# A change to a kernel

A Trainium2 kernel in raw Bass. Each change is traced through the code before it is run; then its result is given, and at the end why.

## The inputs

From the reference program:

~~~python
D_MODEL = 1024
BATCH = 1
SEQ = 512
DEPTH = 2
CTX_LEN = 256
GRID_W = 64
HEAD_DIM = 64
D_MIX = D_MODEL
GROUP_W = D_MIX // 4
Q_BLOCK = 128
ROPE_THETA = 10000.0
NORM_EPS = 1e-6
D_FF = 2816
MLA_HEADS = 4
MLA_Q_RANK = 256
MLA_KV_RANK = 128
MLA_NOPE = 64
MLA_ROPE = 32
MLA_V = 64
RWKV_HEADS = 4
RWKV_N = 64
RWKV_W_LORA = 32
RWKV_A_LORA = 32
RWKV_G_LORA = 64
RWKV_LNX_EPS = 64e-5
NA_HEADS = 4
NA_WIN_R = 8
NA_WIN_C = 16
GQA_Q_HEADS = 4
GQA_KV_HEADS = 2
MLA_COLS = MLA_Q_RANK + MLA_KV_RANK + MLA_ROPE
RWKV_COLS = 3 * GROUP_W + 2 * RWKV_W_LORA + 2 * RWKV_A_LORA + RWKV_G_LORA
NA_COLS = 3 * GROUP_W
GQA_COLS = (GQA_Q_HEADS + 2 * GQA_KV_HEADS) * HEAD_DIM
N_IN_COLS = MLA_COLS + RWKV_COLS + NA_COLS + GQA_COLS
MIX_SPLITS = [MLA_COLS, MLA_COLS + RWKV_COLS, MLA_COLS + RWKV_COLS + NA_COLS]
kernel_name = 'hybrid_parallel_group_diffusion_trunk'
~~~

## The kernel

This version passes the check below. Parts that the changes do not touch are left out, as marked.

~~~python
from contextlib import ExitStack
import numpy as np
import concourse.bass as bass
from concourse import mybir
F32 = mybir.dt.float32
F32R = mybir.dt.float32r
ACT = mybir.ActivationFunctionType
ALU = mybir.AluOpType
AXX = mybir.AxisListType.X
P = 128
D_MODEL, SEQ, CTX, DEPTH, D_FF = 1024, 512, 256, 2, 2816
GRID_W, HEAD = 64, 64
KD = D_MODEL // P
NT = SEQ + CTX
# ... lines 15 to 18 left out
NFH = NF // 2
NTT = NT // P
LT_TILES = SEQ // P
N_MOD = 9 * KD
# ... lines 23 to 26 left out
G_DECAY = float(np.exp(-0.5))
# ... lines 28 to 30 left out
COLS = {}
# ... lines 32 to 35 left out
    COLS[_name] = (_n, _n + _w)
    _n += _w
NCOL = _n
CONSTS = ["ident", "ones", "ones64", "rot_g", "rot_m", "sel_kr", "ident2"]
class Signal:
    def __init__(self, sem, first=0):
        self.sem, self.base = sem, first
    def at(self, n):
        return self.base + n
    def phase_end(self, n):
        self.base += n
def build_trunk(nc, A):
    with ExitStack() as ctx:
# ... lines 49 to 53 left out
        R_T = R_W + 6 * NFH * P * 4
        arena_size = nc.sbuf_usable_end - start
        ctx.enter_context(nc.sbuf_tensor("arena", [P, (arena_size - 64) // 4], F32))
        place = {"T": R_T}
        def at(name, shape, off, dt=F32):
            return nc.alloc_sbuf_tensor_at(name, shape, dt, offset=off)
        def tmp(name, shape, dt=F32):
            n = 4 * int(np.prod(shape[1:]))
            t = at(name, shape, place["T"], dt)
            place["T"] += (n + 31) // 32 * 32
            assert place["T"] <= start + arena_size, (name, place["T"])
            return t
        TOK = NT * 4
# ... lines 67 to 80 left out
        K_ = {n: const[:, i, :] for i, n in enumerate(CONSTS)}
        cols_all = tmp("cols", [P, DEPTH, NCOL])
        mod_all = tmp("mod", [P, DEPTH, 2, N_MOD])
        cols, mod = [cols_all[:, i, :] for i in range(DEPTH)], [mod_all[:, i, :, :] for i in range(DEPTH)]
        moda = tmp("moda", [P, 2, KD])
        small = tmp("small", [P, 16])
        c_raw = tmp("c_raw", [P, KD * 2])
        cond = tmp("cond", [P, 3, KD * 2])
        keep = tmp("keep", [P, KD])
        T0 = place["T"]
        rstd = tmp("rstd", [P, NTX])
        out_sb = [tmp(f"out_sb{i}", [P, NTX]) for i in range(2)]
        gate, glu = out_sb
# ... lines 94 to 102 stand in the diff
        ps = ctx.enter_context(nc.psum_tensor("ps", [P, 8, 512], F32))
        psf = ps[:, :, :].rearrange("p a b -> p (a b)")
        ps_slot = [psf[:, 0:NT], psf[:, 1024:1024 + NT]]
        HALF = SEQ // 2 + 2
# ... lines 107 to 114 left out
        def sem(name, first=0):
            return Signal(ctx.enter_context(nc.semaphore(name)), first)
        raw_loaded = [sem(f"raw_loaded{s}") for s in range(2)]
        hi_ready = [sem(f"w_hi_ready{s}") for s in range(2)]
        lo_ready = [sem(f"w_lo_ready{s}", 1) for s in range(2)]
        block_done = [sem(f"block_done{s}", 1) for s in range(2)]
        evacuated = [sem(f"psum_evacuated{s}", 1) for s in range(2)]
# ... lines 122 to 129 stand in the diff
        sum_ready = sem("sum_of_squares_ready")
        sq_summed, h_squared = sem("h_sq_summed"), sem("h_squared")
        ms_ready, rstd_ready, ln_done = sem("ms_ready"), sem("rstd_ready"), sem("ln_done")
        hn_hi_ready, hn_lo_ready = sem("hn_hi_ready"), sem("hn_lo_ready")
        moda_ready = sem("moda_ready")
        gate_scaled, up_scaled = sem("gate_scaled", 1), sem("up_scaled", 1)
# ... lines 136 to 138 left out
        shifted = [sem(f"out_shifted{s}", 1) for s in range(2)]
        stored = sem("out_stored")
        EPS, LN_Q64, LN_Q96, EPS_KK, EPS_LNX, FOLD, LN_HALF = 0, 1, 2, 3, 4, 5, 7
# ... lines 142 to 148 left out
        def load_block(sp, s, src, kt, use):
            sp.wait_ge(lo_ready[s].sem, lo_ready[s].at(use))
            sp.dma_start(raw[s][:, 0:kt * P], src).then_inc(raw_loaded[s].sem, 16)
# ... lines 152 to 154 left out
        def split_hi(act, s, kt, use):
            act.wait_ge(raw_loaded[s].sem, 16 * use + raw_loaded[s].at(16))
            act.wait_ge(block_done[s].sem, block_done[s].at(use))
            act.activation(w_hi[s][:, 0:kt, :].rearrange("p k n -> p (k n)"), raw[s][:, 0:kt * P],
                           ACT.Copy).then_inc(hi_ready[s].sem, 1)
        def split_lo(dve, s, kt, use):
            dve.wait_ge(hi_ready[s].sem, hi_ready[s].at(use + 1))
            dve.tensor_tensor(w_lo[s][:, 0:kt, :].rearrange("p k n -> p (k n)"), raw[s][:, 0:kt * P],
                              w_hi[s][:, 0:kt, :].rearrange("p k n -> p (k n)").bitcast(F32),
                              ALU.subtract).then_inc(lo_ready[s].sem, 1)
# ... lines 165 to 169 left out
        def product(pe, s, kt, out, mov_hi, mov_lo, nt, tile_ready=None, spans=None, before=0):
            spans = spans or ([(0, 512, 0), (512, NT, 512)] if nt == NT else [(0, 512, 0)])
            for k in range(kt):
                if tile_ready is not None:
                    pe.wait_ge(tile_ready.sem, tile_ready.at(before + k + 1))
# ... lines 175 to 179 left out
            mm.then_inc(block_done[s].sem, 1)
        def stripe_products(pe, out, moving, done):
            for k in range(KD):
                c = 32 * (k % STRIPES)
# ... lines 184 to 202 stand in the diff
                dve.tensor_tensor(mod[l][:, w, j0:j1],
                                  ps[:, bank, 2 * j0:2 * j1].rearrange("p (j w) -> p w j", w=2)[:, w, :],
                                  cols[l][:, a + j0:a + j1], ALU.add).then_inc(mod_ready.sem, 1)
            n += 2
            dve.wait_ge(mod_ready.sem, mod_ready.at(n))
            return n
        FIRST_GROUP = 4
        FIRST_LOADS = ((0, 4), (4, 8), (8, MOD_FIRST))
        def setup():
            n_setup = [0]
            with nc.Block() as block:
                @block.sync
                def _(sp):
                    sp.dma_start(c_raw[:, :], A["cT"]).then_inc(setup_loaded.sem, 16)
# ... lines 217 to 231 stand in the diff
                        pool.tensor_tensor(h_sq[:, :], h[:, k, :], h[:, k, :], ALU.mult).then_inc(h_squared.sem, 1)
                        pool.wait_ge(h_squared.sem, k)
                        pool.wait_ge(sq_summed.sem, k)
                        pool.tensor_tensor(sum_sq[:, 0:NT], sum_sq[:, 0:NT], h_sq[:, :], ALU.add).then_inc(sq_summed.sem, 1)
# ... lines 236 to 238 left out
                def _(act):
                    act.dma_start(h[:, :, :], A["xT"]).then_inc(setup_loaded.sem, 16)
                    act.dma_start(const[:, :, :], A["consts"]).then_inc(setup_loaded.sem, 16)
# ... lines 242 to 247 stand in the diff
                    dve.wait_ge(cond_step.sem, 1)
                    dve.scalar_tensor_tensor(out=cond[:, 1, :], in0=cond[:, 0, :], scalar=1.0, in1=c_raw[:, :],
                                             op0=ALU.add, op1=ALU.mult).then_inc(cond_ready.sem, 1)
                    dve.wait_ge(cond_ready.sem, 1)
                    dve.tensor_scalar(cond[:, 2, :], cond[:, 1, :], 0.5, None, ALU.mult).then_inc(cond_ready.sem, 1)
                    for g in range(MOD_FIRST // FIRST_GROUP):
                        dve.wait_ge(mod_first_ready.sem, g + 1)
                        dve.tensor_copy(mod_row_first[:, g * 512:(g + 1) * 512], ps[:, g, :]).then_inc(mod_copied.sem, 1)
                    dve.wait_ge(mod_turned.sem, MOD_FIRST // FIRST_GROUP)
                    n_setup[0] = mod_finish(dve, 0, 5, 0, MOD_FIRST, 0)
# ... lines 258 to 266 stand in the diff
                                            mod_first_ready)
                    for j in range(MOD_FIRST):
                        if j % FIRST_GROUP == 0:
                            pe.wait_ge(mod_copied.sem, j // FIRST_GROUP + 1)
                        mm = pe.matmul(ps[:, 5, 2 * j:2 * j + 2], mod_row_first[:, j * P:(j + 1) * P],
                                       small[:, FOLD:FOLD + 2], start=True, stop=True)
                        if j % FIRST_GROUP == FIRST_GROUP - 1:
                            mm.then_inc(mod_turned.sem, 1)
            setup_loaded.phase_end(80)
            mod_zeroed.phase_end(1)
            mod_copied.phase_end(MOD_FIRST // FIRST_GROUP)
            mod_turned.phase_end(MOD_FIRST // FIRST_GROUP)
# ... lines 279 to 286 stand in the diff
            a, b = COLS[gain]
            for w in range(2):
                dve.scalar_tensor_tensor(out=moda[:, w, :], in0=mod[l][:, w, (part + 1) * KD:(part + 2) * KD],
                                         scalar=1.0, in1=cols[l][:, a:b], op0=ALU.add,
# ... lines 291 to 294 left out
        def shifts_hi(act, l, part, nt, o=0):
            act.wait_ge(moda_ready.sem, moda_ready.at(2 * o + 2))
            act.activation(hn_hi[:, :, nt:nt + 2], shifts_of(l, part), ACT.Copy).then_inc(hn_hi_ready.sem, 1)
        def shifts_lo(dve, l, part, nt, o=0):
# ... lines 299 to 304 left out
        def gained_hi(act, tile, nt):
            for span, w in tokens_of(nt):
                mm = act.activation(hn_hi[:, bass.ds(tile, 1), span].rearrange("p a t -> p (a t)"),
                                    h[:, bass.ds(tile, 1), span].rearrange("p a t -> p (a t)"), ACT.Identity,
                                    scale=moda[:, w, bass.ds(tile, 1)])
# ... lines 310 to 319 left out
        def rstd_act(act, nt, half):
            act.wait_ge(ms_ready.sem, ms_ready.at(1))
            act.activation(lnv[:, 0:nt].rearrange("p (a t) -> p a t", a=2), sum_view(nt), ACT.Ln,
                           bias=small[:, EPS:EPS + 1], scale=1.0 / D_MODEL).then_inc(ln_done.sem, 1)
            act.wait_ge(ln_done.sem, ln_done.at(1))
            act.activation(rstd[:, 0:nt], lnv[:, 0:nt], ACT.Exp, scale=-0.5,
                           bias=small[:, LN_HALF:LN_HALF + 1] if half else 0.0).then_inc(rstd_ready.sem, 1)
        def sums_pe(pe, nt):
            pe.wait_ge(sum_ready.sem, sum_ready.at(3))
# ... lines 329 to 332 left out
        def sums_dve(dve, nt, half):
            dve.memset(rstd[:, nt:nt + 2 if nt == NT else nt + 4], 0.5 if half else 1.0).then_inc(sum_ready.sem, 1)
            dve.tensor_tensor(h_sq[:, 0:nt], h[:, KD - 1, 0:nt], h[:, KD - 1, 0:nt], ALU.mult).then_inc(sum_ready.sem, 1)
            dve.wait_ge(sum_ready.sem, sum_ready.at(2))
            dve.tensor_tensor(sum_sq[:, 0:nt], sum_sq[:, 0:nt], h_sq[:, 0:nt], ALU.add).then_inc(sum_ready.sem, 1)
        def gained_hi_after(act, s, tile, nt, n):
            act.wait_ge(evacuated[s].sem, n)
            gained_hi(act, tile, nt)
        def square_residual(pool, s, tile, n, summed, first=False):
            pool.wait_ge(evacuated[s].sem, n)
# ... lines 343 to 349 left out
            pool.tensor_tensor(sum_sq[:, 0:NT], sum_sq[:, 0:NT], h_sq[:, :], ALU.add).then_inc(sq_summed.sem, 1)
# ... lines 351 to 364 left out
        def add_residual(dve, s, tile, nt, part, n):
            dve.wait_ge(block_done[s].sem, n)
            for _, span, w in TWO:
# ... lines 368 to 370 left out
                mm = dve.scalar_tensor_tensor(out=hv, in0=ps_slot[s][:, span],
                                              scalar=mod_all[:, layer[0], w, bass.ds(part * KD + tile, 1)],
                                              in1=hv, op0=ALU.mult, op1=ALU.add)
            mm.then_inc(evacuated[s].sem, 1)
        def ffn(l, which, nt, following, mod_plan=None, more=True, fresh=False, nxt=None):
# ... lines 376 to 405 stand in the diff
                            step(i)
                        def load_down(i):
# ... lines 408 to 415 stand in the diff
                @block.gpsimd
                def _(pool):
                    if more:
                        square_residuals(pool, KD // 2)
                @block.scalar
                def _(act):
# ... lines 422 to 430 left out
                    def gate_up(i, half, last):
# ... lines 432 to 434 left out
                        act.wait_ge(gate_scaled.sem, i + gate_scaled.at(half * NFH + 1))
# ... lines 436 to 443 left out
                        act.activation(g_hi[:, bass.ds(i, 1), 0:nt].rearrange("p a t -> p (a t)"), glu[:, 0:nt],
                                       ACT.Copy).then_inc(g_hi_ready.sem, 1)
# ... lines 446 to 455 left out
                    for half in range(2):
# ... lines 457 to 459 left out
                        if half == 1 and nxt:
                            shifts_hi(act, nxt[0], nxt[2], nxt[3], 1)
                        with act.Fori(0, KD // 2 - 1) as i:
                            down(i, half, False)
# ... lines 464 to 471 stand in the diff
                        split_lo(dve, 0, KD, 0)
                        for k in range(KD - 1):
                            gained_lo(dve, k, nt, hn_hi_ready.at(k + 2))
                    sums_dve(dve, nt, True)
                    gained_lo(dve, KD - 1, nt, hn_hi_ready.at(KD + 1))
                    split_lo(dve, 1, KD, 0)
                    dve.wait_ge(rstd_ready.sem, rstd_ready.at(1))
# ... lines 479 to 485 stand in the diff
                        split_lo(dve, 0, nk, i + (b0 + 1))
# ... lines 487 to 492 stand in the diff
                        split_lo(dve, 1, nk, i + (b0 + 1))
                        dve.wait_ge(silu_ready.sem, i + silu_ready.at(half * NFH + 1))
                        dve.wait_ge(up_scaled.sem, i + up_scaled.at(half * NFH + 1))
                        for span, w in tokens_of(nt):
                            mm = dve.scalar_tensor_tensor(out=glu[:, span], in0=glu[:, span],
                                                          scalar=glu[:, nt + w:nt + w + 1], in1=tanh_g[:, span],
                                                          op0=ALU.add, op1=ALU.mult)
                        mm.then_inc(glu_ready.sem, 1)
                        dve.wait_ge(g_hi_ready.sem, i + g_hi_ready.at(half * NFH + 1))
# ... lines 502 to 509 stand in the diff
                            if not last:
                                split_lo(dve, s, NFH, i + (done + 1))
                            elif half == 0:
                                split_lo(dve, s, KD, PER_HALF)
                            elif s == 0 and following:
                                split_lo(dve, 0, KD, 2 * PER_HALF)
                            add_residual(dve, s, i * 2 + s, nt, part + 2, i + block_done[s].at(done + 1))
                            if half == 1 and nxt and not (last and s == 1):
                                gained_lo(dve, i * 2 + s, nxt[3], i * 2 + hn_hi_ready.at(KD + 1 + s + 2))
                    for half in range(2):
# ... lines 520 to 540 stand in the diff
                        pe.wait_ge(gate_scaled.sem, i + gate_scaled.at(half * NFH))
                        if is_first:
                            pe.wait_ge(evacuated[0].sem, evacuated[0].at(half * KD // 2))
                        product(pe, 0, KD, psf[:, 0:1024], hn_hi, hn_lo, nt, hn_lo_ready if first else None, slot_spans(nt), 1)
                        if first:
                            sums_pe(pe, nt)
                        pe.wait_ge(lo_ready[1].sem, i + lo_ready[1].at(b0 + 1))
                        pe.wait_ge(up_scaled.sem, i + up_scaled.at(half * NFH))
# ... lines 549 to 572 stand in the diff
                                pe.wait_ge(evacuated[s].sem, i + evacuated[s].at(half * KD // 2))
                                if first:
                                    pe.wait_ge((gate_scaled, up_scaled)[s].sem, (gate_scaled, up_scaled)[s].at((half + 1) * NFH))
                                product(pe, s, NFH, ps_slot[s], g_hi, g_lo, nt, g_lo_ready if first and s == 0 else None,
                                        before=half * NFH)
# ... lines 578 to 581 left out
            stream_end(2 * PER_HALF)
            for x in (gate_scaled, up_scaled, tanh_ready, silu_ready, glu_ready, g_hi_ready, g_lo_ready):
                x.phase_end(NF)
            for s in range(2):
# ... lines 586 to 606 stand in the diff
                    gained_hi(act, KD - 1, NT)
                    split_hi(act, 1, KD, 0)
                    rstd_act(act, NT, False)
                    def shift(i, s, dst):
                        act.wait_ge(evacuated[s].sem, i + evacuated[s].at(1))
# ... lines 612 to 614 left out
                        mm.then_inc(shifted[s].sem, 1)
# ... lines 616 to 622 left out
                def _(dve):
                    sums_dve(dve, NT, False)
                    gained_lo(dve, KD - 1, NT, hn_hi_ready.at(KD + 1))
                    split_lo(dve, 1, KD, 0)
                    dve.wait_ge(rstd_ready.sem, rstd_ready.at(1))
                    def scale(i, s):
                        dve.wait_ge(block_done[s].sem, i + block_done[s].at(1))
# ... lines 630 to 641 stand in the diff
                        for s in range(2):
                            pe.wait_ge(lo_ready[s].sem, i + lo_ready[s].at(1))
                            pe.wait_ge(evacuated[s].sem, i + evacuated[s].at(0))
                            product(pe, s, KD, psf[:, s * 1024:(s + 1) * 1024], hn_hi, hn_lo, NT,
# ... lines 646 to 650 left out
                        pair(i)
            norm_end()
            stream_end(pairs)
# ... lines 654 to 662 stand in the diff
                    with sp.Fori(1, pairs) as i:
                        for s in range(2):
                            load_block(sp, s, A["wout"][l, i * 2 + s], KD, i)
# ... lines 666 to 670 left out
                def _(act):
                    split_hi(act, 0, KD, 0)
                    for k in range(KD):
                        act.activation(g_hi[:, k, 0:nt], mix[:, k, 0:nt], ACT.Copy).then_inc(mix_hi_ready.sem, 1)
                        if k == 1:
# ... lines 676 to 681 stand in the diff
                            gained_hi_after(act, s, i * 2 + s, nxt[3], i + evacuated[s].at(1))
                    split_hi(act, 0, KD, pairs)
                    gained_hi_after(act, 0, KD - 2, nxt[3], evacuated[0].at(pairs))
                @block.vector
                def _(dve):
# ... lines 687 to 695 left out
                    def step(i, last):
                        for s in range(2):
                            if not last or s == 0:
                                split_lo(dve, s, KD, i + 1)
                            add_residual(dve, s, i * 2 + s, nt, 5, i + block_done[s].at(1))
                            if not (last and s == 1):
                                gained_lo(dve, i * 2 + s, nxt[3], i * 2 + hn_hi_ready.at(s + 2))
# ... lines 703 to 706 left out
                def _(pe):
                    def pair(i, first=False):
                        for s in range(2):
                            pe.wait_ge(lo_ready[s].sem, i + lo_ready[s].at(1))
# ... lines 711 to 716 stand in the diff
            stream_end(pairs)
# ... lines 718 to 723 stand in the diff
        rope = tmp("rope", [P, 4, SEQ])
        bias = tmp("bias", [P, 4, 14 * GRID_W])
        w_mla = tmp("w_mla", [P, 3 * 4 * MLA_D + 256])
# ... lines 727 to 744 left out
        def head_norms():
# ... lines 746 to 756 left out
            first = len(out)
# ... lines 758 to 762 left out
        def qkv(l):
            units, first = head_norms()
# ... lines 765 to 772 left out
            with nc.Block() as block:
# ... lines 774 to 780 left out
                def _(act):
# ... lines 782 to 789 left out
                    def rstd_of(n):
# ... lines 791 to 794 left out
                        act.activation(hln[rows, :], ps_slot[n % 2][rows, :], ACT.Ln, bias=small[rows, EPS:EPS + 1],
                                       scale=inv).then_inc(hln_done.sem, 1)
# ... lines 797 to 799 left out
                        act.activation(hrstd[rows, n % 2, :], hln[rows, :], ACT.Exp, scale=-0.5,
                                       bias=0.0 if lnc is None else small[rows, lnc:lnc + 1]).then_inc(hrstd_ready.sem, 1)
                    for gi, g in enumerate(groups):
# ... lines 803 to 807 left out
                        if gi == 0:
                            for m in range(N_PROJ):
                                act.wait_ge(proj_ready.sem, proj_ready.at(m + 1))
                                ps_proj = ps_projs[m % 2]
                                if m < 8:
                                    dst = (q_mla[m] if m < 4 else k_mla[m - 4])[0:MLA_D, :]
                                    act.activation(dst, ps_proj[0:MLA_D, :], ACT.Copy).then_inc(proj_copied.sem, 1)
                                else:
                                    act.activation(v_mla[:, 3 * (m - 8):3 * (m - 7), :].rearrange("p a b -> p (a b)"),
                                                   ps_proj, ACT.Copy).then_inc(proj_copied.sem, 1)
# ... lines 818 to 940 left out
        scores_ready, biased, max_ready, exp_ready = sem("scores_ready"), sem("scores_biased"), sem("max_ready"), sem("exp_ready")
# ... lines 942 to 948 left out
        def attention(l, nt):
# ... lines 950 to 977 left out
            with nc.Block() as block:
# ... lines 979 to 1026 left out
                def _(act):
                    for n in range(N + 3):
                        if n < N:
# ... lines 1030 to 1033 left out
                            act.activation(probs[:, n % 2, k0:NT], ps_s[n % 2][:, k0:NT], ACT.Exp,
                                           bias=stats[:, n % 4:n % 4 + 1],
                                           accum_out=stats[:, 4 + n % 4:5 + n % 4]).then_inc(exp_ready.sem, 1)
# ... lines 1037 to 1051 left out
                def _(pool):
                    pool.wait_ge(keep_ready.sem, keep_ready.at(2))
                    own = 0
                    for n in range(SHIFTED):
                        t = u[:, U_RW + n, :]
                        wide = lambda c: c.broadcast_to([P, NT])
# ... lines 1058 to 1155 left out
        def rwkv(l, nt, following):
# ... lines 1157 to 1159 left out
            slots = [psf[:, i * 1024:i * 1024 + NT] for i in range(4)]
# ... lines 1161 to 1211 left out
            with nc.Block() as block:
# ... lines 1213 to 1220 left out
                def _(act):
# ... lines 1222 to 1239 left out
                    def decays(r):
                        hp, d = ROUNDS[r]
                        before, through, rest = (f[4], f[3], f[5]) if d == 0 else (f[5], f[6], f[4])
# ... lines 1243 to 1251 left out
                        act.activation(chunk_decay[:, r % 2, :], f[3][:, CH - 1::CH], ACT.Exp,
                                       scale=-G_DECAY).then_inc(exps_out.sem, 1)
# ... lines 1254 to 1294 left out
                    for hp in range(2):
# ... lines 1296 to 1298 left out
                        link(act.activation(f[2][:, :], slots[1], ACT.Ln, bias=small[:, EPS_LNX:EPS_LNX + 1],
                                            scale=1.0 / HEAD))
# ... lines 1301 to 1452 left out
                def _(dve):
# ... lines 1454 to 1477 left out
                    for r, (hp, d) in enumerate(ROUNDS):
# ... lines 1479 to 1488 left out
                        for g in range(GROUPS):
# ... lines 1490 to 1495 left out
                            dve.tensor_tensor(x_inv[:, gs, :], x_inv[:, gs, :], eye, ALU.add).then_inc(x_ready.sem, 1)
# ... lines 1497 to 1522 left out
                        dve.tensor_tensor(trans[:, :, :].rearrange("p (t b) c -> p t b c", b=2), by_chunk(2),
                                          trans[:, :, :].rearrange("p (t b) c -> p t b c", b=2),
                                          ALU.add).then_inc(trans_ready.sem, 1)
                        dve.wait_ge(chunk_ready.sem, chunk_ready.at(2 * r + 2))
                        dve.tensor_tensor(r_eff[:, :], slots[3], ar[:, 1 + r % 2, :], ALU.add).then_inc(reff_ready.sem, 1)
                        dve.wait_ge(sadd_copied.sem, sadd_copied.at(r + 1))
                        for i, c in enumerate(ORDER[d][:-1]):
                            dve.wait_ge(state_mm.sem, state_mm.at(r * (NCH - 1) + i + 1))
                            dve.tensor_tensor(state[:, (i + 1) % 2, :], ps[:, 2 + i % 2, 0:CH], s_add[:, c, :],
                                              ALU.add).then_inc(state_ready.sem, 1)
                        dve.wait_ge(y_ready.sem, y_ready.at(r + 1))
                        dve.wait_ge(yloc_copied.sem, yloc_copied.at(r + 1))
                        if d == 0:
                            dve.tensor_tensor(y_sum[hp][:, :], slots[0], y_loc[:, :], ALU.add).then_inc(round_done.sem, 1)
                        else:
                            link(dve.tensor_tensor(y_loc[:, :], slots[0], y_loc[:, :], ALU.add))
                            dve.tensor_tensor(y_sum[hp][:, :], y_sum[hp][:, :], y_loc[:, :],
                                              ALU.add).then_inc(round_done.sem, 1)
                        dve.wait_ge(round_done.sem, round_done.at(r + 1))
                    for hp in range(2):
# ... lines 1543 to 1545 left out
                        dve.scalar_tensor_tensor(out=f[0][:, :], in0=slots[0], scalar=-1.0 / HEAD, in1=y_sum[hp][:, :],
                                                 op0=ALU.mult, op1=ALU.add).then_inc(fin_v.sem, 1)
# ... lines 1548 to 1556 left out
                        dve.tensor_tensor(mix[:, 2 + hp, :], f[0][:, :], slots[3], ALU.mult).then_inc(fin_v.sem, 1)
# ... lines 1558 to 1585 left out
                    sp.wait_ge(stored.sem, 16)
        setup()
        for l in range(DEPTH):
            last = l == DEPTH - 1
# ... lines 1590 to 1606 stand in the diff
    w = w.reshape(w.shape[:-2] + (r // P, P, c // P, P))
    n = w.ndim
    return np.ascontiguousarray(np.moveaxis(w, [n - 2, n - 3, n - 4, n - 1], [n - 4, n - 3, n - 2, n - 1]))
def blocks(w):
    t = tiles_of(w)
    return t.reshape(t.shape[:-2] + (-1,))
def layout(x, c, ctx, c_ctx, w_mod, b_mod, norm_ffn1, ffn1_w_gu, ffn1_w_down, norm_mix, w_in, w_out,
# ... lines 1614 to 1617 left out
    L = DEPTH
    f = np.float32
    def colsof(v):
        return v.reshape(L, -1, P).transpose(0, 2, 1)
    A = {}
# ... lines 1623 to 1629 stand in the diff
        gus.append(np.stack([g, up], 2).reshape(L, 2 * NF, P, D_MODEL))
    A["wgu"] = np.stack(gus, 1)
    A["wdn"] = np.stack([blocks(w.reshape(L, 2, NFH * P, D_MODEL)) for w in (ffn1_w_down, ffn2_w_down)], 1)
# ... lines 1633 to 1670 left out
def constants():
# ... lines 1672 to 1674 left out
    def rot(widths, offset=0):
        R = np.zeros((P, P))
        at = offset
        for w in widths:
            hf = w // 2
# ... lines 1680 to 1690 left out
    A = {"consts": np.ascontiguousarray(np.stack([mats[n] for n in CONSTS], 1))}
    small = np.zeros((P, 16), f)
    small[:, 0:5] = np.array([1e-6, np.log(HEAD ** -0.5), np.log(MLA_D ** -0.5), 1e-12, 64e-5])
    small[[0, 32, 64, 96], 5] = 1
    small[[1, 33, 65, 97], 6] = 1
# ... lines 1696 to 1699 left out
    def table(axes):
        c, s = [], []
        for axis, w in axes:
            hf = w // 2
# ... lines 1704 to 1719 left out
    for d in range(2):
        before = (i[:, None] < i[None, :]) if d == 0 else (i[:, None] > i[None, :])
# ... lines 1722 to 1736 left out
    A = {n: nc.dram_tensor(n, a.shape, mybir.dt.from_np(a.dtype), kind="ExternalInput").ap()
         for n, a in arrays.items()}
# ... lines 1739 to 1743 left out
~~~

## The check

Each version is built for the chip and then run in the instruction-level simulator with its race detector on. The run must end, and the outputs must be finite and agree with the reference within bounds. A version can fail by a data race, a semaphore race, a deadlock, NaN or inf, wrong values, a read of memory that it has not written, or a refusal by the build. The simulator fills memory that was never written with NaN and refuses most reads of bytes that still belong to an earlier tile. The race detector takes semaphore waits and drains, with what follows from them, as order. Queue order serves between TensorE's matmuls and transposes, except in the row-tile case below; on another engine it does not order a compute instruction's write after an earlier compute instruction's read, whatever the distance. It also counts as data races, when nothing orders them, two engines on one PSUM bank and 32-partition quadrant, reads included; two matmuls from different row tiles of one tiling mode into one bank and quadrant; and two Pool instructions in which different Q7 cores both read or both write the same 16 partitions, the cores being counted from each operand's start partition. A wait on an engine's compute instruction covers its earlier compute instructions. Most reads of SBUF or PSUM bytes last written under another tensor's name are refused, padding included.

## Change 1, to the kernel above

~~~diff
--- before.py
+++ after.py
@@ -94,9 +94,9 @@
         tanh_g = tmp("tanh_g", [P, NT])
         sum_sq = out_sb[1]
         h_sq = tmp("h_sq", [P, NT])
-        MOD_SLOTS = 3
-        mod_row = tmp("mod_row", [P, MOD_SLOTS * P])
-        w_mod = tmp("w_mod", [P, MOD_SLOTS, D_MODEL])
+        w_mod_two = at("w_mod_two", [P, D_MODEL], place["T"] - 2 * TOK)
+        w_mod = [tmp("w_mod_one", [P, D_MODEL]), w_mod_two]
+        cond_rows = tmp("cond_rows", [P, 2, D_MODEL])
         MOD_FIRST = 16
         w_mod_first = at("w_mod_first", [P, MOD_FIRST, D_MODEL], R_N)
         mod_row_first = at("mod_row_first", [P, MOD_FIRST * P], R_T - MOD_FIRST * P * 4)
@@ -122,8 +122,10 @@
         setup_loaded = sem("setup_loaded")
         cond_step, cond_ready = sem("cond_step"), sem("cond_ready")
         mod_ready = sem("mod_ready")
-        mod_loaded = [sem(f"w_mod_loaded{i}") for i in range(MOD_SLOTS)]
-        mod_used = sem("w_mod_used", 1)
+        mod_first_loaded = [sem(f"w_mod_first_loaded{i}") for i in range(3)]
+        mod_loaded = [sem(f"w_mod_loaded{i}") for i in range(2)]
+        mod_used = [sem(f"w_mod_used{i}", 1) for i in range(2)]
+        cond_spread, cond_copied = sem("cond_spread"), sem("cond_copied")
         mod_zeroed = sem("mod_psum_zeroed")
         mod_first_ready = sem("mod_first_rows_ready")
         mod_copied, mod_turned = sem("mod_rows_copied"), sem("mod_rows_turned")
@@ -184,19 +186,49 @@
                 mm = pe.matmul(out[c:c + 2, :], cond[:, 2, 2 * k:2 * k + 2], moving(k), start=(k < STRIPES),
                                stop=(k >= KD - STRIPES))
             mm.then_inc(done.sem, 1)
-        def mod_rows(pe, slots, use):
-            for m in range(slots):
-                pe.wait_ge(mod_loaded[m].sem, use(m) * 16 + mod_loaded[m].at(16))
-            stripe_products(pe, ps[:, 4, 0:slots * P], lambda k: w_mod[:, 0:slots, k * P:(k + 1) * P], mod_used)
-        def mod_turn(pe, slots, bank, column, copied):
-            pe.wait_ge(mod_copied.sem, copied)
-            for m in range(slots):
-                mm = pe.matmul(ps[:, bank, bass.ds((column + m) * 2, 2)], mod_row[:, m * P:(m + 1) * P],
-                               small[:, FOLD:FOLD + 2], start=True, stop=True)
-            mm.then_inc(mod_turned.sem, 1)
-        def mod_copy(dve, slots, ready):
-            dve.wait_ge(mod_used.sem, ready)
-            dve.tensor_copy(mod_row[:, 0:slots * P], ps[:, 4, 0:slots * P]).then_inc(mod_copied.sem, 1)
+        def spread_cond(pe, banks):
+            for w, bank in enumerate(banks):
+                if w == 1 and banks[0] == banks[1]:
+                    pe.wait_ge(cond_copied.sem, cond_copied.at(1))
+                for k in range(KD):
+                    mm = pe.matmul(psf[:, bank * 512 + k * P:bank * 512 + (k + 1) * P],
+                                   cond[:, 2, 2 * k + w:2 * k + w + 1].broadcast_to([P, P]), K_["ident"],
+                                   start=True, stop=True)
+                mm.then_inc(cond_spread.sem, 1)
+        def copy_cond(act, banks):
+            for w, bank in enumerate(banks):
+                act.wait_ge(cond_spread.sem, cond_spread.at(w + 1))
+                act.activation(cond_rows[:, w, :], psf[:, bank * 512:bank * 512 + D_MODEL],
+                               ACT.Copy).then_inc(cond_copied.sem, 1)
+        def spread_end():
+            cond_spread.phase_end(2)
+            cond_copied.phase_end(2)
+        def mod_load(sp, l, buf, j, done):
+            sp.wait_ge(mod_used[buf].sem, mod_used[buf].at(done))
+            sp.dma_start(w_mod[buf][:, :], A["wmod"][l, j]).then_inc(mod_loaded[buf].sem, 16)
+        def mod_slot(dve, l, buf, j, before, wide, last_buf, last_uses):
+            dve.wait_ge(mod_loaded[buf].sem, before * 16 + mod_loaded[buf].at(16))
+            dve.wait_ge(mod_used[last_buf].sem, last_uses + mod_used[last_buf].at(0))
+            for w in range(wide):
+                products = w_mod[buf][:, :].rearrange("p (a b) -> p a b", a=2)
+                mm = dve.scalar_tensor_tensor(out=products if w == wide - 1 else ps[:, 4:7:2, :], in0=products, scalar=1.0,
+                                              in1=cond_rows[:, w, :].rearrange("p (a b) -> p a b", a=2),
+                                              op0=ALU.mult, op1=ALU.mult,
+                                              accum_out=mod_all[:, l, w, bass.ds(j, 1)])
+            mm.then_inc(mod_used[buf].sem, 1)
+        def mod_biased(dve, l, j0, j1, uses, wide=2):
+            for buf, n in enumerate(uses):
+                if n:
+                    dve.wait_ge(mod_used[buf].sem, mod_used[buf].at(n))
+            a = COLS["bmod"][0]
+            for w in range(wide):
+                mm = dve.tensor_tensor(mod[l][:, w, j0:j1], mod[l][:, w, j0:j1], cols[l][:, a + j0:a + j1], ALU.add)
+            mm.then_inc(mod_ready.sem, 1)
+        def mod_end(uses, biased):
+            for buf, n in enumerate(uses):
+                mod_loaded[buf].phase_end(16 * n)
+                mod_used[buf].phase_end(n)
+            mod_ready.phase_end(biased)
         def mod_finish(dve, l, bank, j0, j1, n):
             a = COLS["bmod"][0]
             for w in range(2):
@@ -217,15 +249,14 @@
                     sp.dma_start(cols_all[:, :, :], A["cols"]).then_inc(setup_loaded.sem, 16)
                     for i, (a, b) in enumerate(FIRST_LOADS):
                         sp.dma_start(w_mod_first[:, a:b, :],
-                                     A["wmod"][0, a:b].rearrange("j p n -> p j n")).then_inc(mod_loaded[i].sem, 16)
+                                     A["wmod_first"][a:b].rearrange("j p n -> p j n")).then_inc(mod_first_loaded[i].sem, 16)
                     for s in range(2):
                         sp.dma_start(raw[s][:, 0:KD * P], A["wgu"][0, 0, s]).then_inc(raw_loaded[s].sem, 16)
                     sp.wait_ge(setup_loaded.sem, 80)
                 @block.gpsimd
                 def _(pool):
-                    for x in lo_ready + block_done + evacuated + shifted + [gate_scaled, up_scaled]:
+                    for x in lo_ready + block_done + evacuated + shifted + [gate_scaled, up_scaled] + mod_used:
                         pool.sem_inc(x.sem, 1)
-                    pool.sem_inc(mod_used.sem, 1)
                     pool.wait_ge(setup_loaded.sem, 80)
                     pool.tensor_tensor(sum_sq[:, 0:NT], h[:, 0, :], h[:, 0, :], ALU.mult).then_inc(sq_summed.sem, 1)
                     for k in range(1, KD - 1):
@@ -242,6 +273,7 @@
                     act.dma_start(small[:, :], A["small"]).then_inc(setup_loaded.sem, 16)
                     act.wait_ge(setup_loaded.sem, 80)
                     act.activation(cond[:, 0, :], c_raw[:, :], ACT.Tanh, scale=0.5).then_inc(cond_step.sem, 1)
+                    copy_cond(act, (6, 6))
                 @block.vector
                 def _(dve):
                     dve.memset(ps[:, 0:MOD_FIRST // FIRST_GROUP, :], 0.0).then_inc(mod_zeroed.sem, 1)
@@ -258,9 +290,11 @@
                 @block.tensor
                 def _(pe):
                     pe.wait_ge(cond_ready.sem, 2)
+                    pe.wait_ge(setup_loaded.sem, 80)
+                    spread_cond(pe, (6, 6))
                     pe.wait_ge(mod_zeroed.sem, 1)
                     for i, (a, b) in enumerate(FIRST_LOADS):
-                        pe.wait_ge(mod_loaded[i].sem, 16)
+                        pe.wait_ge(mod_first_loaded[i].sem, 16)
                         for j in range(a, b, FIRST_GROUP):
                             stripe_products(pe, ps[:, j // FIRST_GROUP, :],
                                             lambda k: w_mod_first[:, j:j + FIRST_GROUP, k * P:(k + 1) * P],
@@ -279,8 +313,7 @@
             mod_ready.phase_end(n_setup[0])
             h_squared.phase_end(KD - 2)
             sq_summed.phase_end(KD - 1)
-            for i in range(MOD_SLOTS):
-                mod_loaded[i].phase_end(16)
+            spread_end()
         def tokens_of(nt):
             return [(span, w) for _, span, w in TWO if span.start < nt]
         def norm_gains(dve, l, gain, part, o=0):
@@ -376,30 +409,20 @@
             part = 0 if which == 0 else 6
             gain = "n1" if which == 0 else "n2"
             PER_HALF = NFH + KD // 2
-            ml, mj0, steps, extra = mod_plan or (0, 0, (0, 0), (0, 0))
-            mod_from = [mj0, mj0 + NFH * steps[0] + extra[0]]
-            mod_upto = [mod_from[1], mod_from[1] + NFH * steps[1] + extra[1]]
-            turns = [0]
-            for hf in range(2):
-                turns.append(turns[-1] + (NFH if steps[hf] else 0) + (1 if extra[hf] else 0))
-            n_mod = [0]
-            uses = [[0] * MOD_SLOTS]
-            for hf in range(2):
-                uses.append([n + NFH * (i < steps[hf]) + (i < extra[hf]) for i, n in enumerate(uses[-1])])
-            def mod_load(sp, slot, column, done):
-                sp.wait_ge(mod_used.sem, done)
-                sp.dma_start(w_mod[:, slot, :], A["wmod"][ml, column]).then_inc(mod_loaded[slot].sem, 16)
+            MODS = (NFH + 2, NFH)
+            ml, mj0 = mod_plan or (0, 0)
+            mod_from = (mj0, mj0 + MODS[0])
             with nc.Block() as block:
                 @block.sync
                 def _(sp):
                     for half in range(2):
                         b0 = half * PER_HALF
-                        r, j0 = steps[half], mod_from[half]
+                        j0 = mod_from[half]
                         def step(i, loads=True):
                             for s in range(2 if loads else 0):
                                 load_block(sp, s, A["wgu"][l, which, i * 2 + (half * NF + s)], KD, i + b0)
-                            for s in range(r):
-                                mod_load(sp, s, i * r + (j0 + s), i + mod_used.at(turns[half]))
+                            if mod_plan:
+                                mod_load(sp, ml, 0, i + j0, i + half * MODS[0])
                         if half == 0:
                             step(0, loads=False)
                         with sp.Fori(1 if half == 0 else 0, NFH) as i:
@@ -408,8 +431,9 @@
                             for s in range(2):
                                 load_block(sp, s, A["wdn"][l, which, half, i * 2 + s], NFH, i + (b0 + NFH))
                         load_down(0)
-                        for s in range(extra[half]):
-                            mod_load(sp, s, j0 + NFH * r + s, mod_used.at(turns[half + 1] - 1))
+                        if mod_plan and half == 0:
+                            for n in range(NFH, MODS[0]):
+                                mod_load(sp, ml, 0, j0 + n, n)
                         with sp.Fori(1, KD // 2) as i:
                             load_down(i)
                     next_loads(sp, following, KD, 2 * PER_HALF)
@@ -464,8 +488,6 @@
                         down(KD // 2 - 1, half, True)
                 @block.vector
                 def _(dve):
-                    if mod_plan:
-                        dve.memset(ps[:, 4, :], 0.0).then_inc(mod_zeroed.sem, 1)
                     if fresh:
                         norm_gains(dve, l, gain, part)
                         shifts_lo(dve, l, part, nt)
@@ -479,7 +501,6 @@
                     def gate_up(i, half, last):
                         b0 = half * PER_HALF
                         nk = NFH if last else KD
-                        r = steps[half]
                         dve.wait_ge(block_done[0].sem, i + block_done[0].at(b0 + 1))
                         dve.tensor_tensor(slot_like(gate, nt), slot_all(0, nt), slot_like(rstd, nt),
                                           ALU.mult).then_inc(gate_scaled.sem, 1)
@@ -487,6 +508,8 @@
                         dve.wait_ge(tanh_ready.sem, i + tanh_ready.at(half * NFH + 1))
                         dve.scalar_tensor_tensor(out=tanh_g[:, 0:nt], in0=tanh_g[:, 0:nt], scalar=1.0, in1=gate[:, 0:nt],
                                                  op0=ALU.add, op1=ALU.mult).then_inc(silu_ready.sem, 1)
+                        if mod_plan:
+                            mod_slot(dve, ml, 0, i + mod_from[half], i + half * MODS[0], 2, 0, i + half * MODS[0])
                         dve.wait_ge(block_done[1].sem, i + block_done[1].at(b0 + 1))
                         dve.tensor_tensor(slot_like(glu, nt), slot_all(1, nt), slot_like(rstd, nt),
                                           ALU.mult).then_inc(up_scaled.sem, 1)
@@ -502,8 +525,6 @@
                         dve.tensor_tensor(g_lo[:, bass.ds(i, 1), 0:nt].rearrange("p a t -> p (a t)"), glu[:, 0:nt],
                                           g_hi[:, bass.ds(i, 1), 0:nt].rearrange("p a t -> p (a t)").bitcast(F32),
                                           ALU.subtract).then_inc(g_lo_ready.sem, 1)
-                        if r:
-                            mod_copy(dve, r, i + mod_used.at(turns[half] + 1))
                     def down(i, half, last):
                         done = half * PER_HALF + NFH
                         for s in range(2):
@@ -520,21 +541,19 @@
                         with dve.Fori(0, NFH - 1) as i:
                             gate_up(i, half, False)
                         gate_up(NFH - 1, half, True)
+                        if mod_plan:
+                            for n in range(NFH, MODS[half]):
+                                mod_slot(dve, ml, 0, mod_from[half] + n, n, 2, 0, n)
+                            mod_biased(dve, ml, mod_from[half], mod_from[half] + MODS[half], (sum(MODS[0:half + 1]),))
+                            dve.wait_ge(mod_ready.sem, mod_ready.at(half + 1))
                         if half == 1 and nxt:
                             norm_gains(dve, *nxt[0:3], 1)
                             shifts_lo(dve, nxt[0], nxt[2], nxt[3], 1)
-                        if mod_upto[half] > mod_from[half]:
-                            if extra[half]:
-                                mod_copy(dve, extra[half], mod_used.at(turns[half + 1]))
-                            dve.wait_ge(mod_turned.sem, mod_turned.at(turns[half + 1]))
-                            n_mod[0] = mod_finish(dve, ml, 6 + half, mod_from[half], mod_upto[half], n_mod[0])
                         with dve.Fori(0, KD // 2 - 1) as i:
                             down(i, half, False)
                         down(KD // 2 - 1, half, True)
                 @block.tensor
                 def _(pe):
-                    if mod_plan:
-                        pe.wait_ge(mod_zeroed.sem, mod_zeroed.at(1))
                     def gate_up(i, half, first=False, is_first=False):
                         b0 = half * PER_HALF
                         pe.wait_ge(lo_ready[0].sem, i + lo_ready[0].at(b0 + 1))
@@ -549,24 +568,11 @@
                         if is_first:
                             pe.wait_ge(evacuated[1].sem, evacuated[1].at(half * KD // 2))
                         product(pe, 1, KD, psf[:, 1024:2048], hn_hi, hn_lo, nt, spans=slot_spans(nt))
-                        r = steps[half]
-                        if r:
-                            if not is_first:
-                                mod_turn(pe, r, 6 + half, i * r + (mod_from[half] - r),
-                                         i + mod_copied.at(turns[half]))
-                            mod_rows(pe, r, lambda m: i + uses[half][m])
                     for half in range(2):
                         b0 = half * PER_HALF
                         gate_up(0, half, first=(half == 0), is_first=True)
                         with pe.Fori(1, NFH) as i:
                             gate_up(i, half)
-                        if steps[half]:
-                            mod_turn(pe, steps[half], 6 + half, mod_from[half] + (NFH - 1) * steps[half],
-                                     mod_copied.at(turns[half] + NFH))
-                        if extra[half]:
-                            mod_rows(pe, extra[half], lambda m: uses[half][m] + NFH * (m < steps[half]))
-                            mod_turn(pe, extra[half], 6 + half, mod_from[half] + NFH * steps[half],
-                                     mod_copied.at(turns[half + 1]))
                         def down(i, first):
                             for s in range(2):
                                 pe.wait_ge(lo_ready[s].sem, i + lo_ready[s].at(b0 + NFH + 1))
@@ -586,21 +592,35 @@
                 evacuated[s].phase_end(KD)
             if more:
                 squares_end()
-            mod_used.phase_end(turns[2])
-            mod_zeroed.phase_end(1 if mod_plan else 0)
-            mod_copied.phase_end(turns[2])
-            mod_turned.phase_end(turns[2])
-            mod_ready.phase_end(n_mod[0])
-            for i in range(MOD_SLOTS):
-                mod_loaded[i].phase_end(16 * uses[-1][i])
-        def in_proj(l):
+            if mod_plan:
+                mod_end((sum(MODS),), 2)
+        def in_proj(l, mj0):
             pairs = N_IN // 2
+            mods = N_MOD - mj0
+            rounds, tail = min(mods // 3, pairs - 1), mods - 3 * min(mods // 3, pairs - 1)
+            uses = (2 * rounds + (tail > 0), rounds + (tail > 1))
             with nc.Block() as block:
                 @block.sync
                 def _(sp):
-                    with sp.Fori(1, pairs) as i:
+                    def loads(i, s):
+                        load_block(sp, s, A["win"][l, i * 2 + s], KD, i)
+                    mod_load(sp, l, 0, mj0, 0)
+                    sp.wait_ge(sum_ready.sem, sum_ready.at(3))
+                    def step(i, following):
+                        loads(i + 1, 0)
+                        mod_load(sp, l, 1, i * 3 + (mj0 + 1), i)
+                        loads(i + 1, 1)
+                        mod_load(sp, l, 0, i * 3 + (mj0 + 2), i * 2 + 1)
+                        if following:
+                            mod_load(sp, l, 0, i * 3 + (mj0 + 3), i * 2 + 2)
+                    with sp.Fori(0, rounds - 1) as i:
+                        step(i, True)
+                    step(rounds - 1, tail > 0)
+                    if tail > 1:
+                        mod_load(sp, l, 1, N_MOD - 1, rounds)
+                    for i in range(rounds + 1, pairs):
                         for s in range(2):
-                            load_block(sp, s, A["win"][l, i * 2 + s], KD, i)
+                            loads(i, s)
                 @block.scalar
                 def _(act):
                     act.preload_act_table_set("natural_log_exp_and_others")
@@ -630,12 +650,23 @@
                         dve.wait_ge(shifted[s].sem, i + shifted[s].at(0))
                         dve.tensor_tensor(slot_like(out_sb[s], NT), slot_all(s, NT), slot_like(rstd, NT),
                                           ALU.mult).then_inc(evacuated[s].sem, 1)
-                    with dve.Fori(0, pairs - 1) as i:
+                    with dve.Fori(0, rounds) as i:
+                        scale(i, 0)
+                        split_lo(dve, 0, KD, i + 1)
+                        mod_slot(dve, l, 0, i * 3 + mj0, i * 2, 2, 0, i * 2)
+                        mod_slot(dve, l, 1, i * 3 + (mj0 + 1), i, 2, 0, i * 2 + 1)
+                        scale(i, 1)
+                        split_lo(dve, 1, KD, i + 1)
+                        mod_slot(dve, l, 0, i * 3 + (mj0 + 2), i * 2 + 1, 2, 1, i + 1)
+                    for i in range(rounds, pairs - 1):
                         for s in range(2):
                             scale(i, s)
                             split_lo(dve, s, KD, i + 1)
-                    for s in range(2):
-                        scale(pairs - 1, s)
+                    scale(pairs - 1, 0)
+                    for n in range(tail):
+                        mod_slot(dve, l, n, mj0 + 3 * rounds + n, (2 - n) * rounds, 2, 0, 2 * rounds + n)
+                    mod_biased(dve, l, mj0, N_MOD, uses)
+                    scale(pairs - 1, 1)
                 @block.tensor
                 def _(pe):
                     def pair(i, first=False):
@@ -654,9 +685,11 @@
             for s in range(2):
                 evacuated[s].phase_end(pairs)
                 shifted[s].phase_end(pairs)
+            mod_end((uses[0], uses[1]), 1)
         mix_hi_ready, mix_lo_ready = sem("mix_hi_ready"), sem("mix_lo_ready")
-        def out_proj(l, nt, following, nxt):
+        def out_proj(l, nt, following, nxt, spread):
             pairs = KD // 2
+            COND_BANKS = (4, 6)
             with nc.Block() as block:
                 @block.sync
                 def _(sp):
@@ -676,6 +709,8 @@
                             split_hi(act, 1, KD, 0)
                     act.wait_ge(mix_lo_ready.sem, mix_lo_ready.at(KD))
                     shifts_hi(act, nxt[0], nxt[2], nxt[3])
+                    if spread:
+                        copy_cond(act, COND_BANKS)
                     with act.Fori(0, pairs - 1) as i:
                         for s in range(2):
                             split_hi(act, s, KD, i + 1)
@@ -711,6 +746,8 @@
                             pe.wait_ge(evacuated[s].sem, i + evacuated[s].at(0))
                             product(pe, s, KD, ps_slot[s], g_hi, g_lo, nt,
                                     mix_lo_ready if first and s == 0 else None)
+                    if spread:
+                        spread_cond(pe, COND_BANKS)
                     pair(0, first=True)
                     with pe.Fori(1, pairs) as i:
                         pair(i)
@@ -718,6 +755,8 @@
             for s in range(2):
                 evacuated[s].phase_end(pairs)
             squares_end()
+            if spread:
+                spread_end()
             mix_hi_ready.phase_end(KD)
             mix_lo_ready.phase_end(KD)
         place["T"] = T0
@@ -1590,17 +1629,17 @@
             layer[0] = l
             first = l == 0
             nt = SEQ if last else NT
-            ffn(l, 0, NT, [A["win"][l, s] for s in range(2)], (0, MOD_FIRST, (3, 2), (1, 0)) if first else None, fresh=first,
+            ffn(l, 0, NT, [A["win"][l, s] for s in range(2)], (0, MOD_FIRST) if first else (l, 3 * KD), fresh=first,
                 nxt=(l, "nm", 3, NT))
-            in_proj(l)
+            in_proj(l, (5 if first else 6) * KD)
             qkv(l)
             attention(l, nt)
             rwkv(l, nt, [A["wout"][l, s] for s in range(2)])
-            out_proj(l, nt, [A["wgu"][l, 1, s] for s in range(2)], (l, "n2", 6, nt))
+            out_proj(l, nt, [A["wgu"][l, 1, s] for s in range(2)], (l, "n2", 6, nt), first)
             if last:
                 ffn(l, 1, nt, [], more=False)
             else:
-                ffn(l, 1, nt, [A["wgu"][l + 1, 0, s] for s in range(2)], (l + 1, 0, (3, 3), (3, 3)), nxt=(l + 1, "n1", 0, NT))
+                ffn(l, 1, nt, [A["wgu"][l + 1, 0, s] for s in range(2)], (l + 1, 0), nxt=(l + 1, "n1", 0, NT))
         store()
 def tiles_of(w, rows=P):
     r, c = w.shape[-2:]
@@ -1623,7 +1662,8 @@
     xt = np.concatenate([x[0], ctx[0]], 0)
     A["xT"] = np.ascontiguousarray(xt.T.reshape(KD, P, NT).transpose(1, 0, 2))
     A["cT"] = np.ascontiguousarray(np.stack([c[0], c_ctx], 1).reshape(KD, P, 2).transpose(1, 0, 2)).reshape(P, 2 * KD)
-    A["wmod"] = blocks(w_mod)
+    A["wmod_first"] = blocks(w_mod[0, :, 0:16 * P])
+    A["wmod"] = np.ascontiguousarray(w_mod.transpose(0, 2, 1)).reshape(L, N_MOD, P, D_MODEL)
     gus = []
     for w in (ffn1_w_gu, ffn2_w_gu):
         g, up = blocks(w[:, :, :D_FF]), blocks(w[:, :, D_FF:])
~~~

### Trace

1. Inventory, in diff order.
 - Buffers: `mod_row` and the 3-slot `w_mod` go. `w_mod_one`, `w_mod_two` (laid over earlier bytes) and `cond_rows` arrive.
 - Semaphores: `mod_first_loaded` x3, `mod_loaded` x2, `mod_used` x2 (first=1), `cond_spread`, `cond_copied`.
 - Helpers: the PE-based `mod_rows` and `mod_turn`, and the VectorE `mod_copy`, become `spread_cond`, `copy_cond`, `mod_load`, `mod_slot`, `mod_biased`, `mod_end`. `mod_slot` uses PSUM banks 4 and 6.
 - Setup: first loads come from `wmod_first`; the spread uses banks 6 and 7; Pool presets `mod_used`.
 - `ffn`: modulation moves to VectorE, 13 + 11 columns in buffer 0.
 - `in_proj`: three columns a round over both buffers.
 - `out_proj`: the optional spread uses banks 4 to 7.
 - Calls and host layout: new column ranges, `wmod` transposed, `wmod_first` added.

2. Space. The removed tiles take 3*128*4 + 3*1024*4 = 13824 bytes. The new ones take 4096 + 8192 = 12288. The allocation shrinks. `w_mod_two` starts at `place["T"] - 2 * TOK`, the start of `tanh_g`, and covers its 3072 bytes plus the first 1024 of `h_sq`.

3. Does the `w_mod_two` load meet a live `h_sq`? In `in_proj`, SyncE waits `sum_ready.at(3)` before the first buffer 1 load. The third increment is on the add that reads `h_sq`, so that read is finished. `tanh_g` has no visible use in this phase, and each later phase shown writes `tanh_g` and `h_sq` before reading them. The placement of `lnv` is left out, so nothing is concluded about it.

4. Setup spread. For w=0, `psf[:, 3072:4096]` is banks 6 and 7. The matmul with `K_["ident"]` puts element k*128+n of the conditioning on every partition. For w=1 the PE waits `cond_copied.at(1)` before overwriting. ScalarE waits `cond_spread.at(1)` and then `at(2)`. The PE waits for `cond_ready` 2 and `setup_loaded` 80, which cover both operands. VectorE's memset touches banks 0 to 3 and the folded columns use bank 5. No overlap appears.

5. Lifetime of `cond_rows`. Later tiles are placed again from T0, so it dies after `in_proj`. `out_proj` of layer 0 rebuilds it from `cond`, which lies below T0. It then serves `ffn(0,1)`, `ffn(1,0)` and `in_proj(1)`. Layer 1 has no later use, which agrees with `spread` being `first`. The printed products in `out_proj` use `ps_slot`, banks 0 to 3, while the spread uses 4 to 7.

6. Column ranges. NFH = 11, KD = 8, N_MOD = 72. `ffn(0,0)` makes 16..39: half 0 gives 16..28, enough for gate columns 16..23, and half 1 gives 29..39, completing "nm" before `norm_gains`. `in_proj(0)` makes 40..71. `ffn(0,1)` makes layer 1's 0..23, `ffn(1,0)` 24..47 and `in_proj(1)` 48..71. All 72 are covered, and bias is added once.

7. `ffn` counts. Trip 0: SyncE loads column 16 at `mod_used.at(0)`; VectorE waits for 16. A middle trip, i=5, waits 5 uses and 96 increments. The extras n=11 and n=12 wait 11 and 12 uses. Half 1 starts at use 13 and ends with 24. `mod_end((24,), 2)` agrees, and `mod_ready` rises twice. One load at a time is in flight on the buffer, so 16 increments identify it. No hang follows: `load_down(0)` depends on splits that do not wait for the extra columns.

8. `in_proj` counts. The value of `N_IN` is left out. For layer 1, if `pairs` is above 8, rounds = 8 and tail = 0; uses are 16 and 8. For 32 columns with 11 pairs, rounds = 10 and tail = 2. Round 0 takes 40, 41, 42; round 5 takes 55, 56, 57; round 9 takes 67, 68, 69. The following load is 3*9+43 = 70, and the last is 71 in buffer 1. Tail waits are 20 and 10 earlier uses, totals 21 and 11. In round i, the buffer 0 reload needs use 2i+1, reached by the first slot without needing that reload. The load-and-use chain closes.

9. PSUM in `mod_slot`. `ps[:, 4:7:2, :]` is two full banks of fp32, a 4-byte write that VectorE may make. Both `ffn` and `in_proj` wait `rstd_ready` before any slot, so ScalarE's read of the sums is done, wherever that view lies. Between successive slots, the wait on `mod_used[last_buf]` orders the repeated PSUM writes. The Trainium skill describes one read side and one write side for such streams; all tensor inputs here are in SBUF, starting at partition 0, so the different-quadrant hang does not arise.

10. Inside one slot, with `wide` = 2, is everything ordered? The loop issues two VectorE instructions:
 - w=0: `in0=products`, output `ps[:, 4:7:2, :]`, accumulator to `mod_all[:, l, 0, j]`.
 - w=1: `in0=products`, output `products`, accumulator to `mod_all[:, l, 1, j]`.
 `products` is `w_mod[buf][:, :]`, all 4096 bytes per partition. The first instruction reads those bytes and the second writes them. The only waits, `mod_loaded` and `mod_used[last_buf]`, precede the loop. The increment is on `mm` after the loop, so w=0 raises nothing, and nothing stands between the two.

11. Could some other relation order that pair? The check states that, outside TensorE, queue order does not order a write after an earlier read, whatever the distance. A path would need w=0's completion to be waited upon before w=1. No semaphore carries it and there is no drain. The wait of the next slot covers both instructions only afterwards. The Trainium skill, on the Vector engine, calls the pipeline flush a start-to-start gap and not a data-visibility fence, so it cannot be claimed as order either. The accumulator outputs differ in address and bring no wait. The pair is therefore unordered from the first slot of `ffn(0, 0)`, i=0, column 16, buffer 0, and again at every column.

12. Values under actual timing. Streaming in order would leave w=0 reading intact weights, since w=1 replaces each element later. The products and sums would then be right, so a numerical failure is not the expected symptom; the race report is.

13. Remaining places. `mod_biased` waits for all uses of each buffer, then w=0 and w=1 touch separate columns. In `ffn` the later readers wait `mod_ready.at(half + 1)`. In `in_proj` the block ends after it. The host transpose gives row j*128+p with features in natural order, matching the spread rows. `w_mod[0, :, 0:16 * P]` through `blocks` gives 16 tiles for `wmod_first`. The old `mod_zeroed` waits in `ffn` leave together with their memset.

14. Weighing. Counts, lifetimes and layout close on the printed lines; `lnv` stays open. The fault met first is the in-place write of `w_mod[buf]` by w=1 after the unguarded read by w=0, on every schedule, if the detector follows its stated rule. Some doubt remains because the setup Pool loop prints a similar reuse of `h_sq` beside omitted lines. The forecast is a data race report.

Verdict before the run: it fails with a data race (chance of passing: 35 in 100).

### Result

The version passed the check.

## Why change 1 passed

A near version read memory that it had not written, or went out of bounds:

~~~text
RuntimeError: Attempt to read data for sbuf tensor mod_66 (id: 24) accessed memory that's uninitialized
~~~

From that version to this one:

~~~diff
--- before.py
+++ after.py
@@ -595,5 +595,5 @@
             if mod_plan:
                 mod_end((sum(MODS),), 2)
-        def in_proj(l, mj0, wide):
+        def in_proj(l, mj0):
             pairs = N_IN // 2
             mods = N_MOD - mj0
@@ -654,9 +654,9 @@
                         scale(i, 0)
                         split_lo(dve, 0, KD, i + 1)
-                        mod_slot(dve, l, 0, i * 3 + mj0, i * 2, wide, 0, i * 2)
-                        mod_slot(dve, l, 1, i * 3 + (mj0 + 1), i, wide, 0, i * 2 + 1)
+                        mod_slot(dve, l, 0, i * 3 + mj0, i * 2, 2, 0, i * 2)
+                        mod_slot(dve, l, 1, i * 3 + (mj0 + 1), i, 2, 0, i * 2 + 1)
                         scale(i, 1)
                         split_lo(dve, 1, KD, i + 1)
-                        mod_slot(dve, l, 0, i * 3 + (mj0 + 2), i * 2 + 1, wide, 1, i + 1)
+                        mod_slot(dve, l, 0, i * 3 + (mj0 + 2), i * 2 + 1, 2, 1, i + 1)
                     for i in range(rounds, pairs - 1):
                         for s in range(2):
@@ -665,6 +665,6 @@
                     scale(pairs - 1, 0)
                     for n in range(tail):
-                        mod_slot(dve, l, n, mj0 + 3 * rounds + n, (2 - n) * rounds, wide, 0, 2 * rounds + n)
-                    mod_biased(dve, l, mj0, N_MOD, uses, wide)
+                        mod_slot(dve, l, n, mj0 + 3 * rounds + n, (2 - n) * rounds, 2, 0, 2 * rounds + n)
+                    mod_biased(dve, l, mj0, N_MOD, uses)
                     scale(pairs - 1, 1)
                 @block.tensor
@@ -1632,5 +1632,5 @@
             ffn(l, 0, NT, [A["win"][l, s] for s in range(2)], (0, MOD_FIRST) if first else (l, 3 * KD), fresh=first,
                 nxt=(l, "nm", 3, NT))
-            in_proj(l, (5 if first else 6) * KD, 2 if first else 1)
+            in_proj(l, (5 if first else 6) * KD)
             qkv(l)
             attention(l, nt)
~~~

The place that could most easily break is the context half, w=1, of the modulation columns that `in_proj` now computes. Layer 1 runs `in_proj(l, 6 * KD)`, filling columns 48..71. Its last block handles only `nt = SEQ` tokens, so w=1 looks unnecessary there.

It is still read. `norm_gains` loops `for w in range(2)` over `mod[l][:, w, (part + 1) * KD:(part + 2) * KD]`. The call of `out_proj` passes it `(l, "n2", 6, nt)`, so with part 6 that function reads columns 56..63 for both w; the line in `out_proj` that would call it is left out.

The near version passed `2 if first else 1`. In layer 1 `mod_slot` then accumulated only w=0, and `mod_biased` biased only w=0, so w=1 of 48..71 was never written. The message names `mod_66` and uninitialized memory. It does not name the instruction; the likely reader is that gain, or the shifts from the same tile. The literal `2` in each `mod_slot`, with the default `wide=2` in `mod_biased`, writes both halves first. The deciding rule, that most reads of unwritten memory are refused even when the result is unused, comes from the message and the check.

The in-place write of `w_mod[buf]` after the w=0 read was not reported. Taken literally, the check's sentence on queue order would have flagged it. The result disagrees with that reading, and no run shows why.

The trace in hindsight. Steps 10 and 11 found a real feature of the code: w=1 writes `products` after w=0 read it, with no wait between. Step 14 turned that into a report "on every schedule". The pass refutes this. The printed code does not settle what the detector accepts here (the setup Pool loop that step 14 names is only a hint, since the lines after it are left out), so the literal rule supported suspicion more than that certainty. The pass does not settle the pair on a chip; that is not run.

Step 6 was incomplete. It says "All 72 are covered" after counting only the column index. `mod_all` is `[P, DEPTH, 2, N_MOD]`, and the w axis was never traced to its readers. `norm_gains` with `for w in range(2)` shows that both halves are needed even for the last layer, and `mod_slot(..., 2, ...)` shows that both are written. Step 14 named no risk of this kind.

Step 9 misstates the skill: its Vector engine page gives two SBUF read ports and two write ports per lane, and an instruction with two SBUF tensor inputs reads through both. The step's conclusion stands, because both inputs start at partition 0.

The load and use counts of steps 7 and 8 recount correctly: 24 in `ffn`, and 21 and 11 in `in_proj` of layer 0 if there are 11 pairs, a number that step 8 assumes because `N_IN` is left out. The trace named no other fault.

To carry over. When a change makes the producer of a small table compute by slice, check every axis of the table against its readers, including readers that loop over both halves although one half's result is unused.
